# A change to a kernel

A Trainium2 kernel in raw Bass. Each change is traced through the code before it is run; then its result is given, and at the end why.

## The inputs

From the reference program:

~~~python
D_MODEL = 1024
BATCH = 1
SEQ = 512
DEPTH = 2
HEAD_DIM = 64
A_HEADS = 8
B_HEADS = 4
DILATED_CONFIGS = ((128, 1), (512, 4), (2048, 16))
MAX_WINDOW = 2048
Q_BLOCK = 128
A_WIDTH = A_HEADS * HEAD_DIM
B_QK_WIDTH = B_HEADS * 2 * HEAD_DIM
B_V_WIDTH = B_HEADS * 2 * HEAD_DIM
ATTN_IN = 3 * A_WIDTH + 2 * B_QK_WIDTH + B_V_WIDTH
ATTN_OUT = A_WIDTH + B_V_WIDTH
ATTN_SPLITS = (A_WIDTH, 2 * A_WIDTH, 3 * A_WIDTH, 3 * A_WIDTH + B_QK_WIDTH, 3 * A_WIDTH + 2 * B_QK_WIDTH)
LRU_WIDTH = D_MODEL
LRU_BLOCKS = 8
LRU_BLOCK_WIDTH = LRU_WIDTH // LRU_BLOCKS
LRU_C = 8.0
REC_CONV = 4
FFN_DIM = 3 * D_MODEL
FFN_CONV = 3
N_EVEN = (DEPTH + 1) // 2
N_ODD = DEPTH // 2
NORM_EPS = 1e-6
NEG_INF = -1e30
CHUNK = 64
A_HEADS_2 = 4
A_W = A_HEADS_2 * HEAD_DIM
A_LEFT_CHUNKS = 8
A_MAX_REL = 128
B_Q_LORA = 256
B_KV_LORA = 128
B_NOPE = 64
B_ROPE = 32
B_V = 64
ROPE_THETA = 10000.0
C_HEADS = 4
C_W = C_HEADS * HEAD_DIM
FORGET_BIAS_MEAN = 3.0
CONV_CH = 256
CONV_K = 31
N_BRANCH = 4
def setup_inputs(seed=0):
    out = dict(first_inputs(seed))
    for name, value in second_inputs(seed + 1).items():
        if name != "x":
            out[name + "_2"] = value
    return out
def setup_inputs(seed=0):
    import zlib
    import numpy as np
    out = dict(_drawn_inputs(seed))
    spreads = {}
    factors = {'a_q_norm': 8.0,
     'a_k_norm': 8.0,
     'b_q_norm': 3.624,
     'b_k_norm': 3.981,
     'b_sub_norm': 3.399,
     'b_lam_q1': 8.0,
     'rec_norm': 4.439,
     'rec_gate_a_b': 8.0,
     'rec_gate_x_b': 8.0,
     'ffn_conv_b': 4.51,
     'b_gate_2': 8.0,
     'rel_bias_2': 5.346,
     'g_q_lat_2': 8.0,
     'g_kv_lat_2': 8.0,
     'b_dw_2': 4.952,
     'g_conv_ln_2': 9.099,
     'b_conv_ln_2': 26.928,
     'b_forget_2': 34.472,
     'g_ffn_2': 2.755}
    for name, (base, spread) in spreads.items():
        noise = np.random.default_rng([zlib.crc32(name.encode()), seed]).standard_normal(out[name].shape)
        drawn = base * np.exp(spread * noise) if base else spread * noise
        out[name] = __import__('jax').numpy.asarray(drawn.astype(out[name].dtype))
    for name, factor in factors.items():
        out[name] = (out[name] * factor).astype(out[name].dtype)
    return out
~~~

## The kernel

This version passes the check below. Parts that the changes do not touch are left out, as marked.

~~~python
import math
from contextlib import ExitStack
import numpy as np
import concourse.bass as bass
from concourse import mybir
F32 = mybir.dt.float32
F32R = mybir.dt.float32r
I32 = mybir.dt.int32
ALU = mybir.AluOpType
ACT = mybir.ActivationFunctionType
P = 128
S = 512
NB = 4
# ... lines 14 to 16 left out
NPAIR = 3
LAG = 3
EPS = 1e-6
BIG = 1e30
LOG1P = [2.0 / (2 * i + 1) for i in range(9)]
class Signal:
    def __init__(self, sem):
        self.sem, self.n, self.at = sem, 0, {}
    def tick(self, *events, by=1):
        self.n += by
        for event in events:
            self.at[event] = self.n
        return self.sem, by
class Blank:
    def then_inc(self, sem, by):
        pass
    def wait_ge(self, sem, value):
        pass
# ... lines 35 to 41 stand in the diff
    def wait_ge(self, signal, event=None):
        value = signal.n if event is None else signal.at[event] if self.counted else signal.at.get(event, 0)
        if self.seen.get(signal, 0) < value:
            self.seen[signal] = value
            self.on.wait_ge(signal.sem, value)
def slopes():
    return [2.0 ** (-8.0 * i / 12.0) for i in range(1, 13)]
def small_layout():
# ... lines 50 to 57 left out
    at, out = 0, {}
# ... lines 59 to 62 left out
def fixed_tables():
    ident = np.eye(P, dtype=np.float32)
    blocks = np.zeros((P, P), np.float32)
# ... lines 66 to 78 left out
    common = np.concatenate([ident, blocks, causal, chunk, rope], 1).astype(np.float32)
# ... lines 80 to 88 left out
def program(nc, x_in, small_in, fixed_in, heads_in, rel_in, pos_in, out):
    lay, nsmall = small_layout()
    ctx = ExitStack()
    with ctx:
        def sb(name, shape, dt=F32):
            return ctx.enter_context(nc.sbuf_tensor(name, shape, dt))
        def sem(name):
            return ctx.enter_context(nc.semaphore(name))
        def signal(name):
# ... lines 98 to 125 stand in the diff
        m_causal = common[:, 256:768]
        m_chunk = common[:, 768:1280]
        ropec = common[:, 1280:1284]
        one1024, one256, one128, one1 = (ones[:, i, :] for i in range(4))
        eps = tiny[:, 0:1]
        gq, gqb = tiny[:, 2:3], tiny[:, 3:4]
        lp, le, lam = tiny[:, 4:6], tiny[:, 6:8], tiny[:, 8:9]
# ... lines 133 to 138 stand in the diff
            return small[p0:p1, at:at + 1]
        def tcol(i):
            return tiny[:, 16 + i % 192:17 + i % 192]
        l_slab = [signal(f"l_slab{i}") for i in range(NRAW)]
        l_x = [signal(f"l_x{q}") for q in range(4)]
        l_small, l_common, l_pos = signal("l_small"), signal("l_common"), signal("l_pos")
# ... lines 145 to 147 left out
        product = signal("product")
        mean = signal("mean")
        score, turned, mixed = signal("score"), signal("turned"), signal("mixed")
        w_high = signal("w_high")
        high = signal("high")
        squared, rooted = signal("squared"), signal("rooted")
        risen = signal("risen")
        act = signal("act")
        moved = signal("moved")
        low = signal("low")
        summed = signal("summed")
        inverse = signal("inverse")
        scaled = signal("scaled")
# ... lines 161 to 164 left out
        vec = signal("vec")
        step = signal("step")
        ready = signal("ready")
        w_low = signal("w_low")
# ... lines 169 to 171 left out
        xr = [hi_lo(xs, k) for k in range(8)]
        pieces, place, opens, closes = [], {}, {}, set()
        bank_of = {}
        at_slab = {"n": -1, "at": SLAB, "end": None}
        def put(key, width, spec, group):
            if at_slab["at"] + width > SLAB:
                if at_slab["end"] is not None:
                    closes.add(at_slab["end"])
                at_slab["n"] += 1
                at_slab["at"] = 0
                opens.setdefault(group, []).append(at_slab["n"])
            place[key] = (at_slab["n"], at_slab["at"])
            pieces.append((at_slab["n"], at_slab["at"], width, spec))
            at_slab["at"] += width
            at_slab["end"] = key
        def mat(name, layer, c0, kn=8, segs=None, lead=()):
            return [(name, (layer,) + lead, P * k, segs or [(c0, c0 + P)]) for k in range(kn)]
        gains = [("attn_norm", 0), ("ffn_norm", 0), ("rec_norm", 0), ("ffn_norm", 8), ("g_mix", 0), ("g_ffn", 0),
# ... lines 190 to 198 left out
        def attention_steps(stage, units, fill=(), vfill=(), extra=None):
# ... lines 200 to 229 left out
            for i, stage_ in enumerate(later):
                steps += (extra or {}).get(n_blocks + LAG + i, [])
                steps.append(stage_)
            return steps
        def ends_of(stage, u):
            return [("submean", u), ("subnorm", u)] if stage == "first" and u >= 4 else []
        def is_lam(stage, u):
# ... lines 237 to 250 stand in the diff
        mixed_list = [f for f in mixed_list if f != ("forget", None)]
        fill2 = ([("latents", 0), ("d_input", 0), ("latent_norms", 0), ("d_input", 1), ("latent_parts", 1), ("rope", 0)]
                 + [("b_key", h) for h in range(4)] + [("latent_parts", 0), ("b_values", 0)]
                 + [("b_query", h) for h in range(4)])
        c_heads = {4: 1184, 6: 1440, 5: 1312, 7: 1568}
        steps2 = attention_steps("second", 6, [
# ... lines 257 to 274 left out
        def tensor(T):
            pe = T.on
            free = [None] * 8
            ring = {"banks": [5, 6, 7], "i": -1}
            def next_bank(key):
                ring["i"] = (ring["i"] + 1) % len(ring["banks"])
                bank_of[key] = ring["banks"][ring["i"]]
                return bank_of[key]
            def wait_bank(bank):
                if free[bank] is not None:
                    T.wait_ge(*free[bank])
            def linear(bank, group, specs, rhs, operand, k0=0, k1=None):
                k1 = len(specs) if k1 is None else k1
                for k in range(k0, k1):
                    key = (group, k)
                    if key not in place:
                        put(key, P, specs[k], (group, k0))
                    slab, at = place[key]
                    wh = w_hi[:, slab % NPAIR, at:at + P]
                    wl = w_lo[:, slab % NPAIR, at:at + P]
                    rh, rl = rhs[k]
                    T.wait_ge(w_low, slab)
                    operand(k)
                    if k == 0:
                        wait_bank(bank)
                    pe.matmul(banks[bank][:], wh, rh, start=(k == 0), stop=False)
                    pe.matmul(banks[bank][:], wh, rl, start=False, stop=False)
                    last = pe.matmul(banks[bank][:], wl, rh, start=False, stop=(k == len(specs) - 1))
                    done = ([group] if k == len(specs) - 1 else []) + ([("slab", slab)] if key in closes else [])
                    if done:
                        last.then_inc(*product.tick(*done))
            def sum_over(bank, event, lhs, rhs):
                for i, r in enumerate(rhs):
                    t = pe.matmul(banks[bank][:], lhs, r, start=(i == 0), stop=(i == len(rhs) - 1))
                t.then_inc(*mean.tick(event))
            def x_chunk(m):
                return lambda k: T.wait_ge(low, ("x", m, k))
            def root(m):
                T.wait_ge(summed, (m, 7))
                T.wait_ge(ready, "ones")
                wait_bank(7)
                sum_over(7, ("root", m), one1024, [tmp[:, 0, :]])
                free[7] = (rooted, ("root", m))
            def root_by_token(m):
                T.wait_ge(inverse, ("root", m))
                wait_bank(7)
                for b in range(NB):
                    t = pe.matmul(banks[7][:, b:b + 1], rt[0:1, P * b:P * b + P], ones[0:1, 3, 0:1], start=True, stop=True)
                t.then_inc(*mean.tick(("by_token", m)))
                free[7] = (vec, ("by_token", m))
            def values(group, specs, rhs, m, bank0):
                for k, spec in enumerate(specs):
                    key = (group, k)
                    if key not in place:
                        put(key, 512, spec, (group, 0))
                    slab, at = place[key]
                    wh = w_hi[:, slab % NPAIR, at:at + 512]
                    wl = w_lo[:, slab % NPAIR, at:at + 512]
                    rh, rl = rhs[k]
                    T.wait_ge(w_low, slab)
                    T.wait_ge(low, ("x", m, k))
                    for b in range(NB):
                        if k == 0:
                            wait_bank(bank0 + b)
                        cols = slice(P * b, P * b + P)
                        pe.matmul(banks[bank0 + b][:], rh[:, cols], wh, start=(k == 0), stop=False)
                        pe.matmul(banks[bank0 + b][:], rl[:, cols], wh, start=False, stop=False)
                        last = pe.matmul(banks[bank0 + b][:], rh[:, cols], wl, start=False, stop=(k == len(specs) - 1))
                        done = [(group, "block", b)] if k == len(specs) - 1 else []
                        if b == NB - 1 and key in closes:
                            done.append(("slab", slab))
                        if done:
                            last.then_inc(*product.tick(*done))
            def scores(stage, n, lanes):
                i = n % NB
                w = P * (i + 1)
                for part in range(len(lanes[0])):
                    for k, mats in enumerate(lanes):
                        q, kk = mats[part]
                        first, last = part == 0, part == len(mats) - 1
# ... lines 355 to 360 left out
            def turn(stage, n):
                i, lam_ = n % NB, is_lam(stage, n // NB)
                for k in range(1 if lam_ else 2):
# ... lines 364 to 369 left out
                    t.then_inc(*turned.tick((stage, n, k)))
                    by_act = k == 0 or (stage != "first" and n < 16)
                    free[bk] = (moved if by_act else vec, ("turned", stage, n, k))
            def mix(stage, u, values_of, wait_values):
                lanes = 1 if is_lam(stage, u) else 2
                dv = P // lanes
                for j in range(NB):
                    for k in range(lanes):
                        if j == 0:
                            for n in blocks_of(u):
                                by_act = k == 0 or (stage != "first" and u < 4)
                                T.wait_ge(moved if by_act else vec, ("turned", stage, n, k))
                        wait_values(j)
                        if j == 0 and k == 0:
                            wait_bank(4)
                        t = pe.matmul(banks[4][dv * k:dv * k + dv, P * j:S], values_of(j, k), pt[:, k, j, P * j:S],
                                      start=(j == 0), stop=True, skip_group_check=(j > 0))
                t.then_inc(*mixed.tick((stage, u)))
# ... lines 388 to 442 stand in the diff
                elif what == "mix":
                    if a < 4:
                        mix("first", a, lambda j, k: att[:, 16 + j, 128 * a + 64 * k:128 * a + 64 * k + 64],
# ... lines 446 to 463 stand in the diff
            def network(L, m):
                for part in range(2):
                    for c in range(12 * part, 12 * part + 12):
                        for half in range(2):
                            bank = (2 * c + half) % 6
                            linear(bank, ("up", L, c, half), mat("ffn_w_up", L, P * (c + 24 * half)), xr, x_chunk(m))
                            free[bank] = (taps, ("up", L, c, half))
                            if c == 0 and half == 0:
                                root(m)
                    for o in range(8):
                        bank = (0, 1, 2, 3)[o % 4]
                        linear(bank, ("down", L, part, o), mat("ffn_w_down", L, P * o, 24)[12 * part:12 * part + 12],
                               [hi_lo(hid, k) for k in range(12)],
                               lambda k: T.wait_ge(low, ("hid", L, 12 * part + k)))
# ... lines 478 to 507 left out
            def hybrid(L):
# ... lines 509 to 647 left out
                for o in range(8):
                    bank = (0, 1, 2, 3)[o % 4]
# ... lines 650 to 652 left out
                for part in range(2):
                    for c in range(16 * part, 16 * part + 16):
                        bank = c % 6
# ... lines 656 to 659 left out
                    for o in range(8):
                        bank = (0, 1, 2, 3)[o % 4]
                        linear(bank, ("down2", L, part, o), mat("w_down_2", L, P * o, 32)[16 * part:16 * part + 16],
                               [hi_lo(hid, k) for k in range(16)],
                               lambda k: T.wait_ge(low, ("hid2", L, 16 * part + k)))
# ... lines 665 to 668 left out
        def scalar(A):
            ac = A.on
            high_done = {"n": 0}
            def slab_high(n):
                A.wait_ge(l_slab[n % NRAW], n)
                if n >= NPAIR:
                    A.wait_ge(product, ("slab", n - NPAIR))
                ac.activation(w_hi[:, n % NPAIR, :], raw[:, n % NRAW, :], ACT.Copy).then_inc(*w_high.tick(n))
            def weights(group, k0=0):
                for n in opens.get((group, k0), ()):
# ... lines 679 to 684 stand in the diff
                    A.wait_ge(l_x[c // 2], "x")
                    A.wait_ge(l_small, "small")
                else:
                    A.wait_ge(resid, ("chunk", m, c))
                if gname:
                    ac.activation(xr[c][0], hT[:, c, :], ACT.Identity, scale=col(gname, g0 + c)).then_inc(
                        *high.tick(("x", m, c)))
                if m == 0 and c % 2:
# ... lines 693 to 699 stand in the diff
                        A.wait_ge(summed, (m, c - 2))
                    ac.activation(tmp[:, 1 + c % 2, :], hT[:, c, :], ACT.Square).then_inc(*squared.tick(("x", m, c)))
# ... lines 702 to 708 stand in the diff
                ac.activation(dst, src, ACT.Copy, scale=scale).then_inc(*moved.tick(event))
            def take_high(dst, src, event):
                ac.activation(dst, src, ACT.Copy).then_inc(*high.tick(event))
            def rise(stage, n):
                w = P * (n % NB + 1)
# ... lines 714 to 718 left out
            def unturn(stage, n, mine):
                i, u = n % NB, n // NB
                for k in mine:
                    A.wait_ge(turned, (stage, n, k))
# ... lines 723 to 727 left out
            ac.dma_start(small[:], small_in).then_inc(*l_small.tick("small", by=16))
            for q in range(4):
                ac.dma_start(hT[:, 2 * q:2 * q + 2, :], x_in[:, 2 * q:2 * q + 2, :]).then_inc(*l_x[q].tick("x", by=16))
            ac.dma_start(common[:], fixed_in).then_inc(*l_common.tick("common", by=16))
            ac.dma_start(rp[64:128, :].bitcast(I32), pos_in.broadcast_to([64, S])).then_inc(*l_pos.tick("pos", by=16))
            for c in range(8):
                if c % 2 == 0 and c // 2 < NPAIR:
# ... lines 735 to 776 stand in the diff
                    unturn("first", a, [0])
                elif what == "mix":
                    A.wait_ge(mixed, ("first", a))
                    if a < 4:
                        take_high(y["first", a][0], banks[4][:], ("y", "first", a))
                    else:
                        if a > 4:
                            A.wait_ge(mean, ("sub", a - 1))
                        ac.activation(tmp[:, 1, :], banks[4][:], ACT.Square).then_inc(*squared.tick(("sub", a)))
                elif what == "submean":
# ... lines 787 to 793 stand in the diff
                    take_high(y["first", a][0], tmp[:, 2, :], ("y", "first", a))
                elif what == "out":
                    weights(("attn_out", a[0]), a[1])
            for o in range(8):
# ... lines 798 to 802 left out
            ac.activation(s2, s2, ACT.Exp, scale=-1.0).then_inc(*act.tick("softplus"))
            def network(L, m):
                bc = lay["ffn_conv_b"][0] + 48 * L
                wc = lay["ffn_conv_w"][0] + 144 * L
                for part in range(2):
                    for c in range(12 * part, 12 * part + 12):
                        for half in range(2):
# ... lines 810 to 813 left out
                            A.wait_ge(scaled, ("up", L, c, half))
                            if c >= 3:
                                A.wait_ge(low, ("hid", L, c - 3))
                            ac.activation(tmp[:, 4 + j % 6, :], banks[j % 6][:], ACT.Identity,
                                          bias=small[:, bc + ch:bc + ch + 1],
                                          scale=small[:, wc + 3 * ch + 2:wc + 3 * ch + 3]).then_inc(
# ... lines 820 to 834 left out
            def rec_0(c):
# ... lines 836 to 843 left out
                ac.activation(att[:, 8 + c, :], banks[bx][:], ACT.Identity, bias=col("rec_conv_b", c),
                              scale=col("rec_conv_w", 4 * c + 3)).then_inc(*act.tick(("rec_x", c)))
# ... lines 846 to 1017 left out
        def vector(V):
            ve = V.on
            def chain(t):
                t.then_inc(*step.tick())
# ... lines 1022 to 1057 left out
            def root(m):
                V.wait_ge(rooted, ("root", m))
                ve.reciprocal(rt[:], tmp[:, 3, :]).then_inc(*inverse.tick(("root", m)))
# ... lines 1061 to 1064 left out
            def by_token(m, last_use):
                V.wait_ge(mean, ("by_token", m))
                for event in last_use:
                    V.wait_ge(moved, event)
                ve.tensor_copy(rtok, banks[7][:, 0:NB]).then_inc(*vec.tick(("by_token", m)))
            def values_out(group, event, bank0, dst):
                for b in (0, 2):
                    V.wait_ge(product, (group, "block", b))
                    ve.tensor_scalar(dst(b), banks[bank0 + b][:], rtok[:, b:b + 1], None, ALU.mult).then_inc(
                        *vec.tick(event + (b,)))
# ... lines 1075 to 1121 left out
            ve.memset(tiny[:, 0:1], EPS).then_inc(*ready.tick("ones"))
            for c in range(8):
                chunk(0, c)
            V.wait_ge(l_small, "small")
            ve.tensor_scalar(gq, col("a_q_norm"), -0.125, None, ALU.mult)
            ve.tensor_scalar(gqb, col("b_q_norm"), -0.125, None, ALU.mult)
            ve.tensor_scalar(gs, col("b_sub_norm"), 0.8, None, ALU.mult).then_inc(*vec.tick("gains"))
            l0 = lay["lam"][0]
            ve.tensor_tensor(lp[:, 0:1], small[:, l0:l0 + 1], small[:, l0 + 1:l0 + 2], ALU.mult)
            ve.tensor_tensor(lp[:, 1:2], small[:, l0 + 2:l0 + 3], small[:, l0 + 3:l0 + 4], ALU.mult).then_inc(
                *vec.tick("lam_products"))
            V.wait_ge(act, "lam")
# ... lines 1134 to 1172 stand in the diff
                    tables = [tslots[slots[0]], tslots[slots[-1]]]
                    minimum("first", a, tables, lambda k: V.wait_ge(l_table[slots[k % len(slots)]], ("first", u)))
                elif what == "weigh":
                    weigh("first", a)
                elif what == "unturn":
                    if a < 16:
                        unturn("first", a, 1)
# ... lines 1180 to 1182 left out
                elif what == "subnorm":
                    b = tmp[:, 2, :]
                    V.wait_ge(rooted, ("sub", a))
# ... lines 1186 to 1243 left out
                        ve.tensor_tensor(g, g, v, ALU.mult).then_inc(*vec.tick(("hid", L, c)))
# ... lines 1245 to 1329 left out
            def hybrid(L):
                m = 4 + 2 * L
                def c_head(n):
                    V.wait_ge(product, ("c_head", L, n))
                    V.wait_ge(inverse, ("root", m))
                    ve.scalar_tensor_tensor(out=att[:, n, :], in0=banks[bank_of["c_head", L, n]][:],
                                            scalar=-0.125 if n % 4 < 2 else 1.0, in1=rt[:], op0=ALU.mult,
                                            op1=ALU.mult).then_inc(*scaled.tick(("c_head", L, n)))
# ... lines 1338 to 1344 left out
                def gated(n, c, i):
# ... lines 1346 to 1348 left out
                    V.wait_ge(product, ("proj", L, n, c))
                    t = ve.tensor_tensor(g if n else acc, g, banks[bank_of["proj", L, n, c]][:], ALU.mult)
                    if n:
                        t.then_inc(*vec.tick(("gated", L, n, c)))
                        V.wait_ge(vec, ("gated", L, n, c))
                        V.wait_ge(vec, ("gated_sum", L, i - 8))
                        ve.tensor_tensor(acc, acc, g, ALU.add).then_inc(*vec.tick(("gated_sum", L, i)))
                    else:
# ... lines 1357 to 1363 stand in the diff
                    c_head(n)
                b_forget = col("b_forget", L, 0, 4)
                fx = tmp[0:4, 3, :]
                cx, cn, ce, ca, cb, cs = (fgt[:, k, :] for k in range(6))
                ql = lay["g_q_lat"][0] + 2 * L
                for what, a in steps2:
                    if what == "latents":
                        for n in range(3):
                            V.wait_ge(product, ("latent", L, n))
                            ve.tensor_tensor(att[:, 8 + n, :], banks[bank_of["latent", L, n]][:], rt[:], ALU.mult).then_inc(
                                *scaled.tick(("latent", L, n)))
                    elif what == "latent_parts":
                        r = tmp[:, 4 + a, :]
                        V.wait_ge(rooted, ("latent", L, a))
# ... lines 1378 to 1381 left out
                        for n in ((0, 1), (2,))[a]:
                            g, b = (col("g_kv_lat", L) if a else gl[:, n:n + 1]), att[:, 8 + n, :]
                            V.wait_ge(squared, ("latent", L, n))
# ... lines 1385 to 1534 left out
            def weights(group, k0=0):
                for n in opens.get((group, k0), ()):
                    while low_done["n"] < min(n + NPAIR, NSLAB):
                        slab_low(low_done["n"])
                        low_done["n"] += 1
# ... lines 1540 to 1600 left out
        def sync(Y):
            sy = Y.on
            fetched = {"n": 0}
            def fetch(n):
                if n >= NRAW:
                    Y.wait_ge(w_low, n - NRAW)
                sy.dma_start(raw[:, n % NRAW, :], w_in[n]).then_inc(*l_slab[n % NRAW].tick(n, by=16))
            def until(group, k0=0):
                if (group, k0) in opens:
                    n = opens[group, k0][-1] + NPAIR + NRAW
                    while fetched["n"] < min(n, NSLAB):
                        fetch(fetched["n"])
                        fetched["n"] += 1
# ... lines 1614 to 1616 left out
            def first_tables(u):
                for k, i in enumerate(first_slot(u)):
                    if u >= 2:
                        n, lane = last_use[u]
                        Y.wait_ge(least, ("first", n, k if lane is None else lane))
                    table(i, heads_in[2 * u + k if u < 4 else 4 + u], ("first", u), tslots[i])
            for n in range(NRAW):
# ... lines 1624 to 1637 stand in the diff
                    first_tables(a // NB + 1)
            for L in range(2):
                until(("va2", L))
                for n in range(4):
                    until(("c_head", L, n))
                def rel_load(u):
                    for k in range(2):
                        if L or u:
                            Y.wait_ge(vec, ("rel", L if u else L - 1, 0 if u else 1, k))
                        else:
                            Y.wait_ge(least, ("first", 31, 1))
# ... lines 1649 to 1696 left out
        for engine in (tensor, scalar, vector, gpsimd, sync):
# ... lines 1698 to 1720 left out
    lay, nsmall = small_layout()
    small = np.zeros((P, nsmall), np.float32)
    def put(name, a):
        at, n = lay[name]
        small[:, at:at + n] = np.asarray(a).reshape(P, n)
# ... lines 1726 to 1745 left out
    common, heads = fixed_tables()
# ... lines 1747 to 1754 left out
    weights = np.zeros((NSLAB, P, SLAB), np.float32)
    for i, at, width, (name, lead, k0, segs) in pieces:
# ... lines 1757 to 1768 left out
~~~

## The check

Each version is built for the chip and then run in the instruction-level simulator with its race detector on. The run must end, and the outputs must be finite and agree with the reference within bounds. A version can fail by a data race, a semaphore race, a deadlock, NaN or inf, wrong values, a read of memory that it has not written, or a refusal by the build. The simulator fills memory that was never written with NaN and refuses most reads of bytes that still belong to an earlier tile.

## Change 1, to the kernel above

~~~diff
--- before.py
+++ after.py
@@ -35,7 +35,7 @@
     def issue(self, *a, **k):
         return self
     matmul = transpose = activation = tensor_tensor = tensor_scalar = scalar_tensor_tensor = issue
-    tensor_copy = reciprocal = memset = tensor_tensor_reduce = tensor_tensor_scan = dma_start = issue
+    tensor_copy = reciprocal = tensor_reduce = memset = tensor_tensor_reduce = tensor_tensor_scan = dma_start = issue
 class Engine:
     def __init__(self, on, counted):
         self.on, self.counted, self.seen = on, counted, {}
@@ -98,28 +98,28 @@
             return Signal(sem(name))
         w_in = nc.dram_tensor("in_weights", [NSLAB, P, SLAB], F32, kind="ExternalInput").ap()
         scratch = nc.dram_tensor("forget", [4, S], F32).ap()
+        fgt = sb("fgt", [P, 6, 16])
+        tiny = sb("tiny", [P, 256])
         hT = sb("hT", [P, 8, S])
         xs = sb("xs", [P, 16, S], F32R)
+        with nc.sbuf_tensor("att", [P, 32, S], F32) as att:
+            pass
+        hid = sb("hid", [P, 32, S], F32R)
+        pt = sb("pt", [P, 2, 4, S])
         raw = sb("raw", [P, NRAW, SLAB])
         w_hi = sb("w_hi", [P, NPAIR, SLAB], F32R)
         w_lo = sb("w_lo", [P, NPAIR, SLAB], F32R)
-        small = sb("small", [P, nsmall])
-        common = sb("common", [P, 1284])
-        ones = sb("ones", [P, 4, P])
+        pbuf = sb("pbuf", [P, 6, S])
         aug = sb("aug", [P, 2, S])
         btab = sb("btab", [P, 2, S])
-        pt = sb("pt", [P, 2, 4, S])
-        pbuf = sb("pbuf", [P, 6, S])
         tmp = sb("tmp", [P, 10, S])
-        tiny = sb("tiny", [P, 256])
-        fgt = sb("fgt", [P, 6, 16])
         rp = sb("rp", [P, S])
         rt = sb("rt", [P, S])
+        ones = sb("ones", [P, 4, P])
+        common = sb("common", [P, 1284])
+        small = sb("small", [P, nsmall])
         spb = sb("spb", [P, 5, 8])
         hb = sb("hb", [P, 16])
-        with nc.sbuf_tensor("att", [P, 32, S], F32) as att:
-            pass
-        hid = sb("hid", [P, 32, S], F32R)
         banks = [ctx.enter_context(nc.psum_tensor(f"ps{i}", [P, S], F32)) for i in range(8)]
         ident = common[:, 0:128]
         blocks64 = common[:, 128:256]
@@ -133,6 +133,8 @@
         gs = tiny[:, 9:10]
         rtok = tiny[:, 10:14]
         gl = tiny[:, 14:16]
+        head_sum = [tiny[:, 208 + 16 * i:224 + 16 * i] for i in range(2)]
+        etok = tiny[:, 240:244]
         sp8, s1, s2, s3, s4 = (spb[:, i, :] for i in range(5))
         def col(name, i=0, p0=0, p1=P):
             at = lay[name][0] + i
@@ -237,14 +239,27 @@
             return stage == "first" and u >= 4
         def turn_bank(stage, n, k):
             return 2 + ((k + n) % 2 if is_lam(stage, n // NB) else k)
-        order = [n for c in range(4) for n in (c, 4 + c)] + [8 + n for c in range(4) for n in (c, 4 + c)]
-        fill0 = [f for k in range(4, 17) for f in ([("head", k)] if k < 16 else []) + [("head_norm", k)]]
+        pairs = [(0, 0), (1, 0), (0, 1), (1, 1), (2, 0), (3, 0), (2, 1), (3, 1)]
+        pair_banks = [((5, 6), (7, 5), (6, 7))[p % 3] for p in range(8)]
+        vb_banks = {(0, 0): 6, (0, 1): 6, (1, 0): 5, (1, 1): 6}
+        before0 = {19: [("vb", (0, 0))], 21: [("qk_turn", 7), ("vb", (0, 1))], 23: [("vb", (1, 0))], 25: [("vb", (1, 1))],
+                   1: [("qk_turn", 2)], 2: [("qk", (3, 1))], 0: [("qk", (3, 0))], 3: [("qk_root", 3)]}
+        for p in range(4, 8):
+            n = 4 * p - 12
+            before0[n] = [("qk", (p, 0))]
+            before0[n + 1] = [("qk_turn", p - 1)]
+            before0[n + 2] = [("qk", (p, 1))]
+            before0.setdefault(n + 3, []).insert(0, ("qk_root", p))
+        norm0 = [[("qk_norm", p)] for p in range(3, 8)]
         out_banks = (5, 6, 0, 1, 2, 3, 4, 7)
         early0 = {27: [(0, 0, 4)], 28: [(1, 0, 4)], 29: [(0, 4, 5), (1, 4, 5)], 31: [(0, 5, 6), (1, 5, 6)],
                   32: [(2, 0, 4)], 33: [(3, 0, 4)], 34: [(2, 4, 6), (3, 4, 6)],
                   35: [(o, 6, 7) for o in range(4)] + [(4, 0, 7)], 36: [(5, 0, 7)]}
-        steps0 = attention_steps("first", 8, [(fill0, 0, 26)],
-                                 extra={n: [("out", a) for a in v] for n, v in early0.items()})
+        for n, v in early0.items():
+            before0[n] = [("out", a) for a in v]
+        steps0 = attention_steps("first", 8, vfill=[(norm0[p - 3], 4 * p - 9, 4 * p - 8) for p in range(3, 8)], extra=before0)
+        def qk_ready(n):
+            return pairs.index((n // 4, n % 4 // 2)), n % 2
         forget = ["gather"] + [None] * 5 + ["f0", "f1", "f2", "f3", "f4", "back"] + [None] * 5 + ["sums"]
         tap_list = [("tap", (c, n)) for n in range(31) for c in range(2)]
         mixed_list = [f for pair in zip([("forget", f) for f in forget], tap_list) for f in pair] + tap_list[len(forget):36]
@@ -388,55 +403,88 @@
                 free[4] = (vec, ("subnorm", u)) if lanes == 1 else (low, ("y", stage, u_to_y(stage, u)))
             def u_to_y(stage, u):
                 return u
-            head_specs = {}
-            cols = [0, 128, 256, 384, 512, 640, 768, 896] + [1536 + 128 * i for i in range(8)]
-            def head_product(k):
-                n = order[k]
-                bk = next_bank(("head", k))
-                linear(bk, ("head", k), mat("attn_w_in", 0, cols[n]), xr, x_chunk(0))
-                free[bk] = (scaled, ("head", k))
-            def head_mean(k):
-                bk = next_bank(("head_mean", k))
-                T.wait_ge(squared, ("head", k))
-                T.wait_ge(l_common, "common")
-                wait_bank(bk)
-                sum_over(bk, ("head", k), blocks64, [tmp[:, 4 + k % 2, :]])
-                free[bk] = (rooted, ("head", k))
+            def token_unit(key, bank, c0, blocks, m):
+                name, i = key[:-1], key[-1]
+                for k in range(8):
+                    if (name, k) not in place:
+                        put((name, k), 256, ("attn_w_in", (0,), P * k, [(c0, c0 + 256)]), (name, 0))
+                first = place[name, 0][0]
+                wait_bank(bank)
+                for b in blocks:
+                    o = banks[bank][:, 256 * (b % 2):256 * (b % 2) + 256]
+                    cols = slice(P * b, P * b + P)
+                    for k in range(8):
+                        slab, at = place[name, k]
+                        wh, wl = w_hi[:, slab % NPAIR, at:at + 256], w_lo[:, slab % NPAIR, at:at + 256]
+                        rh, rl = xr[k]
+                        T.wait_ge(w_low, slab)
+                        T.wait_ge(low, ("x", m, k))
+                        pe.matmul(o, rh[:, cols], wh, start=(k == 0), stop=False)
+                        pe.matmul(o, rl[:, cols], wh, start=False, stop=False)
+                        last = pe.matmul(o, rh[:, cols], wl, start=False, stop=(k == 7))
+                        done = [key] if b == blocks[-1] and k == 7 else []
+                        if b == 3 and (name, k) in closes:
+                            done.append(("slab", slab))
+                        if done:
+                            last.then_inc(*product.tick(*done))
+            def qk(p, i):
+                kind, half = pairs[p]
+                bank = pair_banks[p][i]
+                token_unit(("qk", p, i), bank, (0, 512, 1536, 2048)[kind] + 256 * half, (2 * i, 2 * i + 1), 0)
+                free[bank] = (scaled, ("qk", p, i))
+            def qk_turn(p):
+                for c in range(2):
+                    bank = pair_banks[p][c]
+                    for b in range(NB):
+                        T.wait_ge(scaled, ("qk", p, b // 2))
+                        T.wait_ge(l_common, "common")
+                        if b == 0:
+                            wait_bank(bank)
+                        t = pe.transpose(banks[bank][:, P * b:P * b + P],
+                                         tmp[:, 6 + b // 2, 256 * (b % 2) + P * c:256 * (b % 2) + P * c + P], ident)
+                    t.then_inc(*turned.tick(("qk", p, c)))
+                    free[bank] = (vec if c else moved, ("qk", p, c))
             values("va", mat("attn_w_in", 0, 0, segs=[(1024, 1536)]), xr, 0, 0)
             for b in range(NB):
                 free[b] = (moved if b % 2 else vec, ("va", b))
             T.wait_ge(vec, "lam_products")
             T.wait_ge(ready, "ones")
-            pe.matmul(banks[6][:, 0:2], one1, lp, start=True, stop=True).then_inc(*mean.tick("lam"))
-            free[6] = (act, "lam")
-            root(0)
-            head_product(0)
-            root_by_token(0)
-            values("vb", mat("attn_w_in", 0, 0, segs=[(2560, 3072)]), xr, 0, 4)
+            pe.matmul(banks[7][:, 0:2], one1, lp, start=True, stop=True).then_inc(*mean.tick("lam"))
+            free[7] = (act, "lam")
+            T.wait_ge(summed, (0, 7))
             for b in range(NB):
-                free[4 + b] = (moved if b % 2 else vec, ("vb", b))
-            for k in range(6):
-                if 1 <= k < 4:
-                    head_product(k)
-                if 1 <= k < 5:
-                    head_mean(k - 1)
+                t = pe.matmul(banks[4][:, b:b + 1], tmp[:, 0, P * b:P * b + P], one1024[:, 0:1], start=True, stop=True)
+            t.then_inc(*mean.tick("tokens"))
+            free[4] = (vec, "etok")
+            for p, i in ((0, 0), (0, 1), (1, 0)):
+                qk(p, i)
+            qk_turn(0)
+            qk(1, 1)
+            qk(2, 0)
+            qk_turn(1)
+            qk(2, 1)
             def y_first(k):
                 T.wait_ge(low, ("y", "first", k))
             def out_first(o, k0, k1):
                 linear(out_banks[o], ("attn_out", o), mat("attn_w_out", 0, P * o), [y["first", c] for c in range(8)],
                        y_first, k0, k1)
             for what, a in steps0:
-                if what == "head":
-                    head_product(a)
-                elif what == "head_norm":
-                    if a < 16:
-                        head_mean(a)
+                if what == "qk":
+                    qk(*a)
+                elif what == "qk_turn":
+                    qk_turn(a)
+                elif what == "vb":
+                    half, i = a
+                    bank = vb_banks[a]
+                    token_unit(("vb",) + a, bank, 2560 + 256 * half, (2 * i, 2 * i + 1), 0)
+                    free[bank] = (vec, ("vb",) + a)
                 elif what == "score":
                     u = a // NB
                     q, k_ = (u, 4 + u) if u < 4 else (4 + u, 8 + u)
                     if a % NB == 0:
-                        T.wait_ge(inverse, ("head_apply", order.index(q)))
-                        T.wait_ge(inverse, ("head_apply", order.index(k_)))
+                        for n in (q, k_):
+                            p, c = qk_ready(n)
+                            T.wait_ge(vec if c else moved, ("qk", p, c))
                     scores("first", a, [[(att[64 * h:64 * h + 64, q, :], att[64 * h:64 * h + 64, k_, :])] for h in range(2)])
                 elif what == "turn":
                     turn("first", a)
@@ -446,18 +494,15 @@
                             lambda j: T.wait_ge(moved if j % 2 else vec, ("va", j)))
                     else:
                         mix("first", a, lambda j, k: att[:, 20 + j, 128 * (a - 4):128 * (a - 4) + 128],
-                            lambda j: T.wait_ge(moved if j % 2 else vec, ("vb", j)))
+                            lambda j: T.wait_ge(vec, ("vb", (a - 4) // 2, j // 2)))
                 elif what == "submean":
-                    bk = next_bank(("sub", a))
+                    bk = 7
                     T.wait_ge(squared, ("sub", a))
                     wait_bank(bk)
                     sum_over(bk, ("sub", a), one128, [tmp[:, 1, :]])
                     free[bk] = (rooted, ("sub", a))
                 elif what == "out":
-                    ring["banks"] = [7]
-                    ring["i"] = -1
                     out_first(*a)
-            ring["banks"], ring["i"] = [5, 6, 7], -1
             for c, o in enumerate(range(8)):
                 out_first(o, 7 if o < 6 else 0, 8)
                 free[out_banks[o]] = (resid, ("attn", o))
@@ -679,6 +724,10 @@
                     while high_done["n"] < min(n + NPAIR, NSLAB):
                         slab_high(high_done["n"])
                         high_done["n"] += 1
+            def unit_weights(group, i):
+                while high_done["n"] < opens[group, 0][i] + NPAIR:
+                    slab_high(high_done["n"])
+                    high_done["n"] += 1
             def square_chunk(m, c):
                 gname, g0 = gains[m]
                 if m == 0:
@@ -693,7 +742,7 @@
                     return
                 if c == 0:
                     if m:
-                        A.wait_ge(mean, ("root", m - 1))
+                        A.wait_ge(mean, ("root", m - 1) if m > 1 else "tokens")
                     ac.activation(tmp[:, 0, :], hT[:, c, :], ACT.Square).then_inc(*squared.tick(("x", m, c)))
                 else:
                     if c > 2:
@@ -702,7 +751,7 @@
             def root(m):
                 A.wait_ge(mean, ("root", m))
                 A.wait_ge(ready, "ones")
-                if m:
+                if m > 1:
                     A.wait_ge(inverse, ("root", m - 1))
                 ac.activation(tmp[:, 3, :], banks[7][:], ACT.Sqrt, bias=eps, scale=1.0).then_inc(*rooted.tick(("root", m)))
             def copy(dst, src, event, scale=1.0):
@@ -735,42 +784,57 @@
                     slab_high(c // 2)
                     high_done["n"] += 1
                 square_chunk(0, c)
-            def head_square(k):
-                weights(("head", k))
-                A.wait_ge(scaled, ("head", k))
-                if k >= 2:
-                    A.wait_ge(mean, ("head", k - 2))
-                ac.activation(tmp[:, 4 + k % 2, :], att[:, order[k], :], ACT.Square).then_inc(*squared.tick(("head", k)))
-            def head_root(k):
-                A.wait_ge(mean, ("head", k))
-                if k >= 2:
-                    A.wait_ge(inverse, ("head_apply", k - 2))
-                ac.activation(tmp[:, 6 + k % 2, :], banks[bank_of["head_mean", k]][:], ACT.Sqrt, bias=eps,
-                              scale=1.0).then_inc(*rooted.tick(("head", k)))
+            def qk(p, i):
+                unit_weights(("qk", p), i)
+                A.wait_ge(product, ("qk", p, i))
+                if p:
+                    A.wait_ge(summed, ("qk", p - 1, i))
+                ac.activation(tmp[:, 4 + i, :], banks[pair_banks[p][i]][:], ACT.Square).then_inc(*squared.tick(("qk", p, i)))
+            def qk_root(p):
+                A.wait_ge(vec, ("qk_mean", p))
+                ac.activation(head_sum[p % 2], head_sum[p % 2], ACT.Sqrt).then_inc(*rooted.tick(("qk", p)))
+            def qk_turn(p):
+                kind, half = pairs[p]
+                g = (gq, col("a_k_norm"), gqb, col("b_k_norm"))[kind]
+                A.wait_ge(turned, ("qk", p, 0))
+                A.wait_ge(vec, "gains")
+                copy(att[:, 4 * kind + 2 * half, :], banks[pair_banks[p][0]][:], ("qk", p, 0), scale=g)
             def values_out(group, event, bank0, dst):
                 for b in (1, 3):
                     A.wait_ge(product, (group, "block", b))
                     copy(dst(b), banks[bank0 + b][:], event + (b,), scale=rtok[:, b:b + 1])
             weights("va")
             A.wait_ge(mean, "lam")
-            ac.activation(le, banks[6][:, 0:2], ACT.Exp).then_inc(*act.tick("lam"))
-            root(0)
-            head_square(0)
+            ac.activation(le, banks[7][:, 0:2], ACT.Exp).then_inc(*act.tick("lam"))
+            A.wait_ge(mean, "tokens")
+            A.wait_ge(ready, "ones")
+            ac.activation(rtok, banks[4][:, 0:NB], ACT.Sqrt, bias=eps, scale=1.0).then_inc(*rooted.tick("tokens"))
             A.wait_ge(vec, ("by_token", 0))
             values_out("va", ("va",), 0, lambda b: att[:, 16 + b, :])
-            weights("vb")
-            values_out("vb", ("vb",), 4, lambda b: att[:, 20 + b, :])
-            for k in range(6):
-                if 1 <= k < 4:
-                    head_square(k)
-                if 1 <= k < 5:
-                    head_root(k - 1)
+            qk(0, 0)
+            qk(0, 1)
+            qk_root(0)
+            qk(1, 0)
+            qk_turn(0)
+            qk(1, 1)
+            qk_root(1)
+            qk(2, 0)
+            qk_turn(1)
+            qk(2, 1)
+            qk_root(2)
             for what, a in steps0:
-                if what == "head":
-                    head_square(a)
-                elif what == "head_norm":
-                    if a < 16:
-                        head_root(a)
+                if what == "qk":
+                    qk(*a)
+                elif what == "qk_root":
+                    qk_root(a)
+                elif what == "qk_turn":
+                    qk_turn(a)
+                elif what == "vb":
+                    half, i = a
+                    unit_weights(("vb", half), i)
+                    A.wait_ge(product, ("vb",) + a)
+                    copy(att[:, 20 + 2 * i, 256 * half:256 * half + 256], banks[vb_banks[a]][:, 0:256],
+                         ("vb",) + a, scale=rtok[:, 2 * i:2 * i + 1])
                 elif what == "score":
                     rise("first", a)
                 elif what == "unturn":
@@ -787,7 +851,7 @@
                     A.wait_ge(mean, ("sub", a))
                     if a > 4:
                         A.wait_ge(low, ("y", "first", a - 1))
-                    ac.activation(tmp[:, 2, :], banks[bank_of["sub", a]][:], ACT.Sqrt, bias=eps,
+                    ac.activation(tmp[:, 2, :], banks[7][:], ACT.Sqrt, bias=eps,
                                   scale=1.0).then_inc(*rooted.tick(("sub", a)))
                 elif what == "subnorm":
                     A.wait_ge(vec, ("subnorm", a))
@@ -1134,39 +1198,66 @@
             chain(ve.tensor_tensor(lam, le[:, 1:2], le[:, 0:1], ALU.subtract))
             V.wait_ge(step)
             ve.tensor_scalar(lam, lam, 0.2, None, ALU.subtract).then_inc(*vec.tick("lam"))
-            def head_scale(k):
-                V.wait_ge(product, ("head", k))
-                V.wait_ge(inverse, ("root", 0))
-                ve.tensor_tensor(att[:, order[k], :], banks[bank_of["head", k]][:], rt[:], ALU.mult).then_inc(
-                    *scaled.tick(("head", k)))
-            def head_apply(k):
-                n = order[k]
-                g = (gq, col("a_k_norm"), gqb, col("b_k_norm"))[n // 4]
-                b = tmp[:, 6 + k % 2, :]
-                V.wait_ge(rooted, ("head", k))
-                chain(ve.reciprocal(b, b))
+            def qk(p, i):
+                if i == 0 and p > 1:
+                    V.wait_ge(scaled, ("qk", p - 2, 1))
+                V.wait_ge(squared, ("qk", p, i))
+                ve.tensor_reduce(out=head_sum[p % 2][:, 8 * i:8 * i + 8], in_=tmp[:, 4 + i, :].rearrange("p (h e) -> p h e", e=64),
+                                 op=ALU.add, axis=mybir.AxisListType.X).then_inc(*summed.tick(("qk", p, i)))
+                if i:
+                    s_ = head_sum[p % 2].rearrange("p (b h) -> p b h", h=4)
+                    V.wait_ge(summed, ("qk", p, 1))
+                    V.wait_ge(vec, "etok")
+                    ve.scalar_tensor_tensor(out=s_, in0=s_, scalar=1.0 / 64, in1=etok.unsqueeze(2).to_broadcast([P, NB, 4]),
+                                            op0=ALU.mult, op1=ALU.add).then_inc(*vec.tick(("qk_mean", p)))
+            def qk_norm(p):
+                r = head_sum[p % 2]
+                V.wait_ge(rooted, ("qk", p))
+                chain(ve.reciprocal(r, r))
                 V.wait_ge(step)
+                for i in range(2):
+                    if p:
+                        V.wait_ge(turned, ("qk", p - 1, 1))
+                    ve.tensor_tensor(tmp[:, 6 + i, :].rearrange("p (h e) -> p h e", e=64),
+                                     banks[pair_banks[p][i]][:].rearrange("p (h e) -> p h e", e=64),
+                                     r[:, 8 * i:8 * i + 8].unsqueeze(2).to_broadcast([P, 8, 64]), ALU.mult).then_inc(
+                        *scaled.tick(("qk", p, i)))
+            def qk_turn(p):
+                kind, half = pairs[p]
+                g = (gq, col("a_k_norm"), gqb, col("b_k_norm"))[kind]
+                V.wait_ge(turned, ("qk", p, 1))
                 V.wait_ge(vec, "gains")
-                V.wait_ge(squared, ("head", k))
-                ve.scalar_tensor_tensor(out=att[:, n, :], in0=att[:, n, :], scalar=g, in1=b, op0=ALU.mult,
-                                        op1=ALU.mult).then_inc(*inverse.tick(("head_apply", k)))
-            root(0)
-            head_scale(0)
-            by_token(0, [])
+                ve.tensor_scalar(att[:, 4 * kind + 2 * half + 1, :], banks[pair_banks[p][1]][:], g, None, ALU.mult).then_inc(
+                    *vec.tick(("qk", p, 1)))
+            V.wait_ge(rooted, "tokens")
+            ve.tensor_scalar(etok, banks[4][:, 0:NB], EPS, EPS, ALU.add, ALU.mult).then_inc(*vec.tick("etok"))
+            ve.reciprocal(rtok, rtok).then_inc(*vec.tick(("by_token", 0)))
             V.wait_ge(vec, ("by_token", 0))
             values_out("va", ("va",), 0, lambda b: att[:, 16 + b, :])
-            values_out("vb", ("vb",), 4, lambda b: att[:, 20 + b, :])
-            for k in range(6):
-                if 1 <= k < 4:
-                    head_scale(k)
-                if k >= 2:
-                    head_apply(k - 2)
+            qk(0, 0)
+            qk(0, 1)
+            qk_norm(0)
+            qk(1, 0)
+            qk_turn(0)
+            qk(1, 1)
+            qk_norm(1)
+            qk(2, 0)
+            qk_turn(1)
+            qk(2, 1)
+            qk_norm(2)
             for what, a in steps0:
-                if what == "head":
-                    head_scale(a)
-                elif what == "head_norm":
-                    if a > 4:
-                        head_apply(a - 1)
+                if what == "qk":
+                    qk(*a)
+                elif what == "qk_norm":
+                    qk_norm(a)
+                elif what == "qk_turn":
+                    qk_turn(a)
+                elif what == "vb":
+                    half, i = a
+                    V.wait_ge(product, ("vb",) + a)
+                    V.wait_ge(moved, ("vb",) + a)
+                    ve.tensor_scalar(att[:, 21 + 2 * i, 256 * half:256 * half + 256], banks[vb_banks[a]][:, 256:512],
+                                     rtok[:, 2 * i + 1:2 * i + 2], None, ALU.mult).then_inc(*vec.tick(("vb",) + a))
                 elif what == "score":
                     u = a // NB
                     slots = first_slot(u)
@@ -1357,7 +1448,7 @@
                         t.then_inc(*vec.tick(("gated", L, n, c), ("gated_sum", L, i)))
                 root(m)
                 c_head(0)
-                by_token(m, [("va", 1), ("va", 3), ("vb", 1), ("vb", 3)] if L == 0 else [("va2", 0, 1), ("va2", 0, 3)])
+                by_token(m, [("va", 1), ("va", 3), ("vb", 1, 1)] if L == 0 else [("va2", 0, 1), ("va2", 0, 3)])
                 V.wait_ge(vec, ("by_token", m))
                 values_out(("va2", L), ("va2", L), 0, lambda b: att[:, 16 + b, :])
                 for n in range(1, 4):
@@ -1624,14 +1715,14 @@
                 fetch(n)
                 fetched["n"] += 1
             until("va")
-            until(("head", 0))
-            until("vb")
-            for k in range(1, 4):
-                until(("head", k))
+            for p in range(3):
+                until(("qk", p))
             first_tables(0)
             for what, a in steps0:
-                if what == "head":
-                    until(("head", a))
+                if what == "qk":
+                    until(("qk", a[0]))
+                elif what == "vb":
+                    until(("vb", a[0]))
                 elif what == "out":
                     until(("attn_out", a[0]), a[1])
                 elif what == "score" and a % NB == 0 and a // NB + 1 < 8:
~~~

### Trace

1. Hunks in order.
 - `Blank`: adds a `tensor_reduce` stub.
 - SBUF: declarations reordered; every shape stays.
 - `tiny`: `head_sum` at columns 208–239, `etok` at 240–243.
 - Schedule: `pairs`, `pair_banks`, `vb_banks`, `before0`, `norm0`.
 - TensorE: `token_unit`, `qk`, `qk_turn` replace `head_product`/`head_mean`; root(0) and its by-token product go; submean is fixed on bank 7.
 - ScalarE: `unit_weights`, `qk`, `qk_root`, `qk_turn`, changed waits in `square_chunk` and `root`.
 - VectorE: `qk`, `qk_norm`, `qk_turn`, new token reciprocal; `by_token` waits on `("vb", 1, 1)`.
 - Sync: `until` by pair.

2. Space and aliasing. `att` is declared and closed just before `hid`, so both still start at one address with equal size (32·512·4 bytes). The sum is unchanged. `tcol` spans 16 to 207, so 208–243 is free of it, and 240+4 ≤ 256. No overlap.

3. Arithmetic. The old path normalised q·rt with eps inside. The new one takes raw q: mean(q²) + eps·(ms+eps), where `etok` is `(banks[4] + EPS) * EPS`. Dividing raw q by the root of that equals the old q·rt/sqrt(mean(q²rt²)+eps). The factor 1.0/64 is applied in the `scalar_tensor_tensor`. The values agree algebraically.

4. Layout. Unit i holds blocks 2i and 2i+1, each 256 columns (4 heads × 64). The reduce gives 8 sums at `8 * i`, so `(b h)` with h=4 fits `etok` broadcast over h. The transpose takes `256 * (b % 2) + P * c` from `tmp[:, 6 + b // 2]`, and feature rows land in `att[4*kind + 2*half + c]`. Weight columns 0/512/1536/2048 + 256·half match the removed `cols`. For u=4, q=8 gives pair (2,0), p=4; k=12 gives (3,0), p=5. Correct.

5. PSUM flags. Two groups share a bank: the second block's `start` clears the bank's bits, as the Trainium skill's PSUM page says, but not data. The first block has already finished with k=7, so nothing adds to it later. Four transposes into one bank accumulate nothing either. Closed.

6. Banks. p=0 uses (5,6), p=1 (7,5), p=2 (6,7), repeating. `qk(1,0)` in bank 7 waits on `(act, "lam")`. `qk(1,1)` in bank 5 follows `qk_turn(0)`, whose free is `moved ("qk",0,0)`. `qk(2,0)` in bank 6 waits on `vec ("qk",0,1)`. Middle: `qk(4,0)` at step 4 in bank 7 follows turn 2 at step 1. Last: `qk(7,1)` at 18 in bank 5 follows turn 6 at 17. `vb` (0,0) at 19 uses bank 6, freed by turn 6; (1,0) at 23 uses bank 5, freed by turn 7 at 21. ScalarE and VectorE reading one bank at once? Norm waits on `rooted`, which lies after both squares; vector `vb` waits on `moved` first. No collision.

7. SBUF reuse. `tmp[:,4+i]` is rewritten after `summed (p-1,i)`. `tmp[:,6+i]` is rewritten after `turned (p-1,1)`. `head_sum[p%2]` is rewritten only after `scaled (p-2,1)`; its same-engine reads follow `summed`, `rooted` and `step`. The skill's warning on same-engine read-after-write is met by those waits.

8. Removed root(0). `square_chunk(1,0)` now waits on `"tokens"`, the new reader of `tmp[:,0]`. ScalarE `root(1)` loses its wait on root 0, but no printed line of that stage writes or reads `tmp[:,3]` or `rt` any more. `rtok` is written by Sqrt, then inverted after `rooted "tokens"`; TensorE frees bank 4 by `etok`. ScalarE waits on `("by_token",0)` before using `rtok`. The later `by_token` waits on `moved ("vb",1,1)`, the last ScalarE reader. Ordered.

9. Step order. Norm p is at 4p−9, after `qk(p,1)` at 4p−10 and the root at 4p−9; turn p is at 4p−7. Scores at 8 need p=2,3 (turned at 1 and 5); at 16, p=4,5 (9 and 13); at 24, p=6,7 (17 and 21). Mix u=4 comes after step 19 plus the lag, `vb` (0,1) at 21. u=6 needs 23 and 25. For p=3 the order is 0, 2, 3, 5. No reversed wait is visible.

10. Slabs. `unit_weights` takes `opens[group,0][i]`, and one group has 2048 columns. Does conversion reach far enough? With two slabs s and s+1 per group, i=0 converts through s+2, needing s−1 closed by the previous unit; i=1 converts through s+3, needing s closed inside unit (p,1), which TensorE can run. SLAB is left out; a 512 value would stall on slab s+3 during unit (p,0), since three pairs cannot hold four slabs. The indexing by i fits two slabs, so this stays a residual risk.

11. GpSimd is unchanged: does `w_low` still advance? Its `weights` catches up with `while low_done["n"] < ...`, and an absent group yields `()`, so a later call covers earlier slabs in order. Its callers are left out. `low` is declared among the signals ticked by vector work, so the lows of x and y need not interleave there. This closes only as far as the printed lines allow.

12. Operands. VectorE instructions with a PSUM input take only one; the second is SBUF `r`, broadcast by step 0. The reduce reads SBUF. Transposes write fp32 to PSUM. The token product has one moving column, as the old by-token product did. `tensor_reduce` exists in the dry pass. No illegal form is seen.

13. Weighing. No certain fault was met. The riskiest new access is the transpose back into the bank that the norm has just read; `T.wait_ge(scaled, ("qk", p, b // 2))` with `wait_bank` closes it. Remaining doubt is a stall over slabs (SLAB and the GpSimd callers are not printed). The forecast is a pass.

Verdict before the run: it passes the check (chance of passing: 73 in 100).

### Result

The version passed the check. It also gave the right result on a Trainium2 chip.

## Why change 1 passed

A near version failed with a data race:

~~~text
PsumBankConflict: PSUM bank conflict (core 0): Activation READ(ps4) and the earlier PE WRITE(ps4) both use PSUM bank 4, partitions 0-31, and nothing orders them: the earlier instruction is PE instruction #101 and engine Activation is only synchronized with PE instructions through #97.
Prior Instruction I-10303 :  PE Matmult out=[dt.float32@ps4_set+3:[[512, 128], [1, 1]]] in=[dt.float32@ones_set:[[512, 128], [1, 1]], dt.float32@tmp_set+384:[[5120, 128], [1, 128]]] start_tensor_calc=True stop_tensor_calc=True tile_size=(128, 128) tile_position=(0, 0)  update:S[mean]++1
[cut]
~~~

From that version to this one:

~~~diff
--- before.py
+++ after.py
@@ -450,5 +450,6 @@
             T.wait_ge(vec, "lam_products")
             T.wait_ge(ready, "ones")
-            pe.matmul(banks[4][:, 8:10], one1, lp, start=True, stop=True).then_inc(*mean.tick("lam"))
+            pe.matmul(banks[7][:, 0:2], one1, lp, start=True, stop=True).then_inc(*mean.tick("lam"))
+            free[7] = (act, "lam")
             T.wait_ge(summed, (0, 7))
             for b in range(NB):
@@ -805,5 +806,5 @@
             weights("va")
             A.wait_ge(mean, "lam")
-            ac.activation(le, banks[4][:, 8:10], ACT.Exp).then_inc(*act.tick("lam"))
+            ac.activation(le, banks[7][:, 0:2], ACT.Exp).then_inc(*act.tick("lam"))
             A.wait_ge(mean, "tokens")
             A.wait_ge(ready, "ones")
@@ -1229,7 +1230,6 @@
                 ve.tensor_scalar(att[:, 4 * kind + 2 * half + 1, :], banks[pair_banks[p][1]][:], g, None, ALU.mult).then_inc(
                     *vec.tick(("qk", p, 1)))
-            V.wait_ge(mean, "tokens")
+            V.wait_ge(rooted, "tokens")
             ve.tensor_scalar(etok, banks[4][:, 0:NB], EPS, EPS, ALU.add, ALU.mult).then_inc(*vec.tick("etok"))
-            V.wait_ge(rooted, "tokens")
             ve.reciprocal(rtok, rtok).then_inc(*vec.tick(("by_token", 0)))
             V.wait_ge(vec, ("by_token", 0))
~~~

The place most easily broken is the start-up use of PSUM bank 4, where TensorE, ScalarE and VectorE meet in a short span. Four token products write `banks[4][:, b:b + 1]`. ScalarE's Sqrt reads the bank after `A.wait_ge(mean, "tokens")`, VectorE's `etok` read follows `V.wait_ge(rooted, "tokens")`, and `free[4] = (vec, "etok")` holds back the next writer. Each access waits for the one before.

The near version put the lambda product in `banks[4][:, 8:10]`. Its Exp waited only for `mean` "lam", while TensorE, which waited for `summed` but not for that Exp, went on to the token products in the same bank. The message fits: ScalarE is synchronized through PE #97, likely the lambda product, and #101 is four later, the last of `NB = 4` token products (`ps4_set+3`, `tmp_set+384` = 128·3). Different columns did not help. The message and the Trainium skill's PSUM page agree that the rule goes by bank and partitions, not by address.

Here lambda uses `banks[7][:, 0:2]`, and `free[7] = (act, "lam")` delays `qk(1, 0)`, that bank's next writer. The `rooted` wait now also precedes the `etok` read; the skill counts two engines' reads of one bank as a collision too. That pair alone was not run.

The trace in hindsight. The forecast was right. The deciding steps are 6, where bank 7 waits on `(act, "lam")`, and 8, which lists `rooted "tokens"` and the freeing of bank 4 by `etok`. Step 8 never asks whether the Sqrt and the `etok` read could meet in bank 4, and step 13 names the transpose as riskiest instead, so the main risk is closed only in part. Step 10 rests on the unprinted `SLAB`, step 11 on unprinted GpSimd callers, and its remark that `low` is "ticked by vector work" is a guess. The result settles both stall doubts: the run ended with right values, in the simulator and on the chip.

To carry over. When a change parks several small products in one PSUM bank, list every engine's access to that bank in time order, reads included, and find the wait between each neighbouring pair on different engines; separate columns do not make them safe.
